# A change to a kernel

A Trainium2 kernel in raw Bass. Each change is traced through the code before it is run; then its result is given, and at the end why.

## The inputs

From the reference program:

~~~python
D_MODEL = 2048
BATCH = 1
SEQ = 256
DEPTH = 1
DEC_BATCH = 8
DEC_SEQ = 16
PAST_LEN = 256
CHUNK = 64
N_META = 16
H_ATT = 4
DQK_ATT = 128
DV_ATT = 256
H_M = 4
DQK_M = 128
DV_M = 256
D_FF = 4 * D_MODEL
N_BUCKETS = 32
MAX_DISTANCE = 128
Q_BLOCK = 128
M_BLOCK = 64
EPS = 1e-6
NEG = -1e30
ATT_QK = H_ATT * 2 * DQK_ATT
ATT_V = H_ATT * DV_ATT
M_QK = H_M * DQK_M
M_V = H_M * DV_M
N_IN = 2 * ATT_QK + ATT_V + 2 * M_QK + M_V + 2 * H_M + M_V
kernel_name = 'hymba_diffattn_mlstm_stream_step'
_drawn_inputs = setup_inputs
def setup_inputs(seed: int = 0) -> dict:
    key = jax.random.key(seed)
    ks = jax.random.split(key, 32)
    f32 = jnp.float32
    def nrm(k, shape, s):
        return s * jax.random.normal(k, shape, f32)
    return {
        'x_prompt': nrm(ks[0], (BATCH, SEQ, D_MODEL), 1.0),
        'x_sample': nrm(ks[1], (DEC_BATCH, DEC_SEQ, D_MODEL), 1.0),
        'cache_k': nrm(ks[2], (DEPTH, DEC_BATCH, PAST_LEN, H_ATT, 2 * DQK_ATT), 1.0),
        'cache_v': nrm(ks[3], (DEPTH, DEC_BATCH, PAST_LEN, H_ATT, DV_ATT), 1.0),
        'state_C': nrm(ks[4], (DEPTH, DEC_BATCH, H_M, DV_M, DQK_M), 1.0),
        'state_n': nrm(ks[5], (DEPTH, DEC_BATCH, H_M, DQK_M), 1.0),
        'state_m': nrm(ks[6], (DEPTH, DEC_BATCH, H_M), 1.0),
        'meta_tokens': nrm(ks[7], (N_META, D_MODEL), 1.0),
        'rel_bias': nrm(ks[8], (N_BUCKETS, H_ATT), 0.5),
        'norm1_g': 1.0 + nrm(ks[9], (DEPTH, D_MODEL), 0.02),
        'w_in': nrm(ks[10], (DEPTH, D_MODEL, N_IN), D_MODEL ** -0.5),
        'b_i': nrm(ks[11], (DEPTH, H_M), 0.1),
        'b_f': 3.0 + nrm(ks[12], (DEPTH, H_M), 0.1),
        'q_norm_g': 1.0 + nrm(ks[13], (DEPTH, DQK_ATT), 0.02),
        'k_norm_g': 1.0 + nrm(ks[14], (DEPTH, DQK_ATT), 0.02),
        'lambda_q1': nrm(ks[15], (DEPTH, DQK_ATT), 0.1),
        'lambda_k1': nrm(ks[16], (DEPTH, DQK_ATT), 0.1),
        'lambda_q2': nrm(ks[17], (DEPTH, DQK_ATT), 0.1),
        'lambda_k2': nrm(ks[18], (DEPTH, DQK_ATT), 0.1),
        'subln_g': 1.0 + nrm(ks[19], (DEPTH, DV_ATT), 0.02),
        'mnorm_g': 1.0 + nrm(ks[20], (DEPTH, M_V), 0.02),
        'w_out': nrm(ks[21], (DEPTH, D_MODEL, D_MODEL), D_MODEL ** -0.5),
        'norm2_g': 1.0 + nrm(ks[22], (DEPTH, D_MODEL), 0.02),
        'w_up': nrm(ks[23], (DEPTH, D_MODEL, D_FF), D_MODEL ** -0.5),
        'w_down': nrm(ks[24], (DEPTH, D_FF, D_MODEL), D_FF ** -0.5),
    }
def setup_inputs(seed=0):
    import zlib
    import numpy as np
    out = dict(_drawn_inputs(seed))
    spreads = {}
    factors = {'q_norm_g': 4.987, 'k_norm_g': 2.852, 'subln_g': 5.732, 'mnorm_g': 8.0, 'norm2_g': 3.436}
    for name, (base, spread) in spreads.items():
        noise = np.random.default_rng([zlib.crc32(name.encode()), seed]).standard_normal(out[name].shape)
        drawn = base * np.exp(spread * noise) if base else spread * noise
        out[name] = __import__('jax').numpy.asarray(drawn.astype(out[name].dtype))
    for name, factor in factors.items():
        out[name] = (out[name] * factor).astype(out[name].dtype)
    return out
~~~

## The kernel

This version passes the check below. Parts that the changes do not touch are left out, as marked.

~~~python
import math
from contextlib import ExitStack
import concourse.bass as bass
from concourse import mybir
P = 128
D = 2048
KT = D // P
SEQ, BD, TD, PAST, META = 256, 8, 16, 256, 16
CHUNK = 64
NH, DQ, DV = 4, 128, 256
DFF = 4 * D
NS = BD * TD
NPR = META + SEQ
TOK = NS + NPR
ROWS = (NS, P, P, NPR - 2 * P)
STARTS = (NPR, 0, P, 2 * P)
SAMPLE = slice(NPR, TOK)
LIVE = slice(META, TOK)
TAIL = ROWS[3]
KEYS = PAST + TD
ATTW = NH * 2 * DQ
N_MQ = 2 * ATTW + NH * DV
N_GATE = N_MQ + 2 * NH * DQ + NH * DV
N_MO = N_GATE + 2 * NH
EPS = 1e-6
NEG = -1e30
BUCKETS, MAXDIST = 32, 128
SPAN = 2 * NPR
RELMAX = NPR - 1
LAM_INIT = 0.8 - 0.6 * math.exp(0.0)
ATT_SCALE = DQ ** -0.5
QKEYS = (P + META, NPR)
F32 = mybir.dt.float32
F32R = mybir.dt.float32r
ALU = mybir.AluOpType
ACT = mybir.ActivationFunctionType
T_QK = 0
T_AV = 16
T_M = 24
T_HEADS = 42
T_OUT = 48
T_OUT2 = 56
STATE_LOADS = (41, 46, 49, 52)
T_MLP = 64
# ... lines 45 to 53 stand in the diff
    def __init__(self):
        self.of, self.count = {}, {}
    def add(self, key, bank):
        n = self.count.get(bank, 0)
        self.of[key] = (bank, n)
        self.count[bank] = n + 1
    def __getitem__(self, key):
        return self.of[key]
STEPS = [x for n in range(BD) for x in (("p", n // 2, n % 2), n)]
def is_stream(step):
    return isinstance(step, int)
def keys_of(step):
    return KEYS if is_stream(step) else QKEYS[step[2]]
def w_parts(step):
    if is_stream(step):
        return [(0, P), (P, P), (None, P)]
    nk = keys_of(step)
    return [(at, min(P, nk - at)) for at in range(0, nk, P)]
FIRST_PAIR, PER_PAIR, TILE_LATER = 4, 8, 4
BLOCKS_AT = (-4, -3, -2, -1)
STEP_AT = (("scores", 0), ("exp", 0), ("weights", 0), ("turn", 3), ("out", 4), ("osum", 4), ("oroot", 5), ("oturn", 7))
OUT_STEPS = ("osum", "oroot", "oturn")
HEAD_AT = (("rows", 0), ("decay", 0), ("scores", 1), ("expo", 1), ("ksw", 1), ("weigh", 3), ("cn", 4),
# ... lines 77 to 110 left out
        for what, at in HEAD_AT:
# ... lines 112 to 121 left out
Y_STARTS = (NPR, META, META + P)
# ... lines 123 to 137 left out
def plan_banks():
    u = Uses()
    u.add("g1", 4)
    for k in range(KT):
        u.add(("xT", k), k % 5)
# ... lines 143 to 192 left out
def build(nc, x_prompt, x_sample, cache_k, cache_v, state_C, state_n, state_m, meta_tokens, rel_bias, norm1_g,
# ... lines 194 to 199 left out
    with ctx:
# ... lines 201 to 212 left out
        a_hi = sb("a_hi", [P, KT, TOK], F32R)
        a_lo = sb("a_lo", [P, KT, TOK], F32R)
# ... lines 215 to 244 left out
        g1 = sb("g1", [P, KT])
# ... lines 246 to 264 left out
        with ExitStack() as s:
            xn = sb("xn", [P, 4, D], scope=s)
# ... lines 267 to 322 left out
        def S(name):
            if name not in names:
                names[name] = sem(name)
            return names[name]
# ... lines 327 to 339 left out
        def read_out(e, *keys):
            for key in keys:
                b, n = uses[key]
                e.wait_ge(free[b], n + 1)
# ... lines 344 to 367 left out
        def split_hi(e, pair, j, after=None):
            for q in range(4):
                slot = 2 * j + q // 2
                if isinstance(pair, int) and pair == 0 and j == 0 and q % 2 == 0:
                    e.wait_ge(S(f"w_first{slot}"), 16)
                else:
                    e.wait_ge(raw_landed[slot], 16 * pair + 16)
                if not (isinstance(pair, int) and pair == 0 and j == 0):
                    e.wait_ge(w_used, 8 * pair + 4 * j + q - 3)
                e.activation(w_hi[:, q], raw[:, slot, 4 * (q % 2):4 * (q % 2) + 4, :], ACT.Copy).then_inc(hi_ready, 1)
                if after:
                    after(q)
        def split_lo(e, pair, j, after=None):
            for q in range(4):
                slot = 2 * j + q // 2
                e.wait_ge(hi_ready, 8 * pair + 4 * j + q + 1)
                e.tensor_tensor(w_lo[:, q], raw[:, slot, 4 * (q % 2):4 * (q % 2) + 4, :],
                                w_hi[:, q].bitcast(F32), ALU.subtract).then_inc(lo_ready, 1)
                if after:
                    after(q)
        def mm_tile(e, pair, j, hi, lo, before=None, after=None, at=slice(0, TOK), used=None, each=None):
            for q in range(4):
                out = acc[j][:, at]
                if q == 0 and not (isinstance(pair, int) and pair == 0):
                    e.wait_ge(acc_free, (2 * pair + j if used is None else used) - 1)
                e.wait_ge(lo_ready, 8 * pair + 4 * j + q + 1)
                if before:
                    before(q)
                for kk in range(4):
                    k = 4 * q + kk
                    if each:
                        each(k)
                    e.matmul(out, w_hi[:, q, kk], hi[:, k, at], start=k == 0, stop=False, skip_group_check=True)
                    e.matmul(out, w_hi[:, q, kk], lo[:, k, at], start=False, stop=False, skip_group_check=True)
                    last = e.matmul(out, w_lo[:, q, kk], hi[:, k, at], start=False, stop=k == KT - 1,
                                    skip_group_check=True)
                last.then_inc(w_used, 1)
                if after:
                    after(q)
# ... lines 407 to 411 left out
        def mm_out(e, t, after=None):
            half, c = out_at(t)
            def free(k, r):
                if half == 0 and c == 0:
                    if r == 1:
                        read_out(e, ("o", STEPS[-1]))
# ... lines 418 to 421 left out
                elif c == 0:
                    read_out(e, *LAST_IN_BANK)
# ... lines 424 to 427 left out
            def products(q, r):
# ... lines 429 to 432 left out
                out, rows = out_banks(half, c)[r][:], slice(Y_STARTS[r], Y_STARTS[r] + P)
                e.matmul(out, a_hi[:, k, rows], hi_w, start=k % 8 == 0, stop=False, skip_group_check=True)
                e.matmul(out, a_hi[:, k, rows], lo_w, start=False, stop=False, skip_group_check=True)
                last = e.matmul(out, a_lo[:, k, rows], hi_w, start=False, stop=k % 8 == 7, skip_group_check=True)
# ... lines 437 to 441 left out
            for qs in joined or ((0,), (1,), (2,), (3,)):
# ... lines 443 to 447 left out
                if after:
                    for q in qs:
                        after(t, q)
# ... lines 451 to 460 left out
        def mm_down(e, g, c2, half, tail=False):
            def products(kq, q, r):
# ... lines 463 to 466 left out
                out, rows = down_banks[half][r][:], slice(Y_STARTS[r], Y_STARTS[r] + P)
                e.matmul(out, a_hi[:, k, rows], hi_w, start=k == 0, stop=False, skip_group_check=True)
                e.matmul(out, a_hi[:, k, rows], lo_w, start=False, stop=False, skip_group_check=True)
                last = e.matmul(out, a_lo[:, k, rows], hi_w, start=False, stop=k == KT - 1, skip_group_check=True)
                if k == KT - 1 and r < 2:
                    last.then_inc(S("y_summed"), 1)
                if r == 2:
                    last.then_inc(w_used, 1)
            for kq in range(4):
                pair, j = g * KT + 4 * c2 + (T_MLP // 2 + KT // 2 + 2 * half + kq // 2), kq % 2
                for qs in ((0,), (1,), (2, 3)) if tail and kq == 3 else ((0,), (1,), (2,), (3,)):
                    e.wait_ge(lo_ready, 8 * pair + 4 * j + qs[-1] + 1)
                    e.wait_ge(S("u_lo_made"), KT * g + (4 * kq + qs[-1] + 3))
                    for r in range(3):
                        for q in qs:
                            products(kq, q, r)
        def tile_done(e, pair, j, quarters=4):
            e.wait_ge(w_used, 8 * pair + 4 * j + quarters)
        n_mean, n_root = stage[:, 0:2], stage[:, 2:4]
        def pair_cols(u):
            return LIVE if u < 4 else slice(0, TOK)
        @block.gpsimd
        def _(e):
            def dma(out, in_, name):
                return e.dma_start(out, in_).then_inc(S(name), 16)
            e.memset(ident[:], 0.0).then_inc(S("consts"), 1)
            e.memset(ones[:], 1.0).then_inc(S("consts"), 1)
            e.wait_ge(S("consts"), 2)
            e.affine_select(out=ident[:], in_=ident[:], compare_op=ALU.not_equal, fill=1.0, base=0,
                            pattern=[[-1, P]], channel_multiplier=1).then_inc(S("consts"), 1)
            later = slice(4 * P, D)
            dma(xn[0:META, 1, later], meta_tokens[:, later], "x_small")
            e.wait_ge(S("tail_zero"), 2)
            dma(xn[0:TAIL, 3, later], x_prompt[0, 2 * P - META:SEQ, later], "x_small")
# ... lines 501 to 506 stand in the diff
                dma(g2[:], norm2_g[0].rearrange("(k p) -> p k", p=P), "params")
                dma(g_q[:], q_norm_g.rearrange("o p -> p o"), "params")
                dma(g_k[:], k_norm_g.rearrange("o p -> p o"), "params")
                dma(g_sub[:], subln_g[0].rearrange("(k p) -> p k", p=P), "params")
                dma(g_m[:], mnorm_g[0].rearrange("(k p) -> p k", p=P), "params")
                for n, l in enumerate((lambda_q1, lambda_k1, lambda_q2, lambda_k2)):
                    dma(lamv[:, n:n + 1], l.rearrange("o p -> p o"), "params")
                for h in range(NH):
                    dma(relb[BUCKETS * h:BUCKETS * (h + 1)], rel_bias[:, h:h + 1], "params")
                dma(gate_b[:, 0:1], b_i.rearrange("o h -> h o"), "params")
                dma(gate_b[:, 1:2], b_f.rearrange("o h -> h o"), "params")
                dma(m0[:], state_m[0].rearrange("b h -> h b"), "params")
                for h in range(NH):
                    dma(oh[BUCKETS * h:BUCKETS * (h + 1)], onehot, "params")
            read_out(e, "gates")
            dma(fpre[0:NH], gate8[NH:2 * NH], "f_moved")
            for h in range(NH):
                read_out(e, ("rb", h, 0), ("rb", h, 1))
                dma(bias_rows[h], rb_rows[:, h], "rb_out")
            e.wait_ge(S("x_squared"), 4)
            read_out(e, *[("xT", k) for k in range(KT)])
            read_out(e, "rstd")
            e.wait_ge(S("rb_out"), 16 * NH)
# ... lines 530 to 534 left out
            for h in range(NH):
# ... lines 536 to 538 left out
                for i in range(2):
                    dma(bias_p[:, h, i * QKEYS[0]:i * QKEYS[0] + QKEYS[i]],
                        bass.AP(tensor=bias_rows.tensor, offset=at - META - P * i,
# ... lines 542 to 554 left out
            read_out(e, "gcols")
# ... lines 556 to 562 left out
            read_out(e, *[("av", j) for j in range(8)])
# ... lines 564 to 566 left out
            dma(vp[2 * P:NPR], av_rows[0:TAIL, 3], "v_stored")
# ... lines 568 to 597 left out
            for h in range(NH):
                read_out(e, ("cn", h, 3))
# ... lines 600 to 602 left out
                for j in range(4):
                    rows = slice(32 * j, 32 * j + 32)
# ... lines 605 to 608 left out
                if h + 2 < NH:
                    read_out(e, ("hT", 0, h), ("hT", 1, h))
                    load_vo(h + 2, 0)
                    load_vo(h + 2, 1)
            read_out(e, "nout")
# ... lines 614 to 621 left out
            e.memset(st4[:, 4], 0.0).then_inc(S("u_lo_made"), 1)
            with e.Fori(0, GROUPS) as g:
                with e.Fori(0, KT // 2) as i:
                    for j in range(2):
                        e.wait_ge(S("u_hi_made"), KT * g + 2 * i + j + 1)
                        e.tensor_tensor(a_lo[:, bass.ds(2 * i + j, 1), LIVE], n_sq[:, j:j + 1, LIVE],
                                        a_hi[:, bass.ds(2 * i + j, 1), LIVE].bitcast(F32),
                                        ALU.subtract).then_inc(S("u_lo_made"), 1)
            for n, (r, c) in enumerate(Y_PLAN[:-3]):
                e.wait_ge(S("y_added"), Y_OUT + 12 * (GROUPS - 1) + n + 1)
                cs = slice(4 * c * P, 4 * (c + 1) * P)
                out = y_sample.rearrange("b t d -> (b t) d") if r == 0 else y_prompt[0, (r - 1) * P:r * P]
                dma(out[:, cs], y_rows[:, r, cs], "y_stored")
            e.wait_ge(S("y_stored"), 16 * (len(Y_PLAN) - 3))
            e.wait_ge(S("n_stored"), 32)
            e.wait_ge(S("m_stored"), 32)
            e.wait_ge(S("k_stored"), 16 * 8)
            e.wait_ge(S("C_stored"), 32 * NH)
            e.wait_ge(S("Cp_stored"), 64 * NH)
        @block.sync
        def _(e):
            xs, xp = x_sample.rearrange("b t d -> (b t) d"), x_prompt[0]
            for c in range(4):
# ... lines 645 to 652 stand in the diff
                e.dma_start(raw[:, c // 2, 4 * (c % 2):4 * (c % 2) + 4],
                            w_in[0, 4 * c * P:4 * (c + 1) * P, 0:P].rearrange("(k p) n -> p k n", p=P)).then_inc(landed, 16)
            load_tile(e, 0, 1, w_in[0], 0, P)
            with e.Fori(1, T_M // 2) as p:
                for j in range(2):
                    load_tile(e, p, j, w_in[0], 0, p * (2 * P) + P * j)
            def spill(tile):
                if T_M + 8 <= tile < T_OUT:
                    e.wait_ge(acc_free, tile + 1)
                    e.dma_start(mv_mo[tile - T_M - 8], stage[:, tile % 2]).then_inc(S(f"spilled{tile % 2}"), 16)
            def load_x(c):
                if c == 0:
                    e.wait_ge(S("mix_lo_made"), 8)
                cs = slice(4 * c * P, 4 * (c + 1) * P)
                e.dma_start(y_rows[:, 0, cs], xs[:, cs]).then_inc(S(f"x_back{c}"), 16)
                e.dma_start(y_rows[:, 1:3, cs], xp[:, cs].rearrange("(r p) n -> p r n", p=P)).then_inc(S(f"x_back{c}"), 16)
            def load_keys(b, i):
                if b:
                    e.wait_ge(S("blocks_turned"), 4 * (b - 1) + i + 1)
                for j in range(4):
                    e.dma_start(kc[32 * j:32 * j + 32, i].rearrange("p (x d) -> p x d", d=32),
                                bass.AP(tensor=cache_k.tensor, offset=(b * PAST + 2 * i) * ATTW + 32 * j,
                                        ap=[[8 * ATTW, 32], [P, 16], [1, 32]])).then_inc(S(f"kc_in{i}"), 16)
# ... lines 676 to 689 left out
            read_out(e, *[("xT", k) for k in range(KT)])
            read_out(e, "rstd")
# ... lines 692 to 697 left out
                load_tile(e, t // 2, t % 2, w_in[0], 0, col, behind=behind_load(t))
                spill(t - 3)
            for t in range(T_OUT, T_MLP):
                half, c = out_at(t)
                load_rows(e, t // 2, t % 2, w_out[0], (8 * half + 4 * (t % 2)) * P, 4 * c * P, behind=behind_load(t))
                spill(t - 3)
                if T_OUT + 2 <= t < T_OUT + 6:
                    load_x(t - T_OUT - 2)
            with e.Fori(0, GROUPS) as g:
                with e.Fori(0, KT // 2) as i:
                    for j in range(2):
                        load_tile(e, g * KT + i + T_MLP // 2, j, w_up[0], 0, g * D + i * (2 * P) + P * j)
                with e.Fori(0, 4) as c:
                    for kq in range(4):
                        load_rows(e, g * KT + 2 * c + (T_MLP // 2 + KT // 2 + kq // 2), kq % 2, w_down[0],
                                  g * D + kq * 4 * P, c * (4 * P))
            for r in range(3):
                e.wait_ge(S("y_added"), Y_OUT + 12 * GROUPS - 2 + r)
                cs = slice(12 * P, D)
                out = y_sample.rearrange("b t d -> (b t) d") if r == 0 else y_prompt[0, (r - 1) * P:r * P]
                e.dma_start(out[:, cs], y_rows[:, r, cs]).then_inc(S("y_stored_last"), 16)
            e.wait_ge(S("y_stored_last"), 48)
        @block.scalar
# ... lines 721 to 743 stand in the diff
                             accum_out=st4[0:ROWS[r], 0, r:r + 1]).then_inc(S("x_squared"), 1)
                e.wait_ge(S("x_squared"), r + 1)
            def rows_and_gates(r):
                square_rows(r)
                if r == 1:
                    e.wait_ge(S("gw_in"), 16)
                    e.wait_ge(S("gw_padded"), 1)
                    e.activation(gw_hi, gw_raw[:], ACT.Copy).then_inc(S("gw_hi_made"), 1)
            split_hi(e, 0, 1, after=rows_and_gates)
            e.wait_ge(S("x_mean"), 1)
            e.activation(st4[:, 2], st4[:, 1], ACT.Ln).then_inc(S("x_ln"), 1)
            e.wait_ge(S("x_ln"), 1)
            e.activation(st4[:, 3], st4[:, 2], ACT.Exp, scale=-0.5).then_inc(S("x_root"), 1)
            split_hi(e, 1, 0)
            def gate_work():
                for slot, what, n in GATE_PLAN:
                    yield slot
                    if what == "lam":
                        b = take(e, "lam")
                        taken(e.activation(lame[:], b[:, 0:2], ACT.Exp), "lam")
                    elif (what, n) == ("gate", 4):
                        e.wait_ge(S("f_abs"), 1)
                        e.activation(crow[0:NH], lf[0:NH], ACT.Exp, scale=-1.0).then_inc(S("f_exp"), 1)
# ... lines 767 to 774 left out
            for t in range(2, 8):
                split_hi(e, (t + 1) // 2, (t + 1) % 2, after=lambda q: side())
            side.finish()
            with e.Fori(4, T_AV // 2) as p:
                split_hi(e, p, 1)
                split_hi(e, p + 1, 0)
# ... lines 781 to 789 left out
            def qk_norm(t, q):
# ... lines 791 to 794 left out
                elif q == 2:
# ... lines 796 to 801 left out
                    read_out(e, ("n", u, 0), ("n", u, 1))
# ... lines 803 to 810 left out
            for t in range(T_AV, T_M):
                split_hi(e, (t + 1) // 2, (t + 1) % 2, after=lambda q: qk_norm(t, q))
            def att_work():
                for slot, what, n in ATT_PLAN:
# ... lines 815 to 829 left out
                    elif what == "turn":
# ... lines 831 to 837 left out
                        if len(wide) < len(parts):
# ... lines 839 to 841 left out
                            ins = e.activation(wT[0:TAIL, n % 2, 2], w[0:TAIL, x * P:(x + 1) * P], ACT.Copy)
# ... lines 843 to 858 left out
                    elif what == "oturn":
                        b = take(e, ("oT", step))
                        for half in range(2):
# ... lines 862 to 867 left out
                            else:
                                _, h, i = step
                                at = META + i * P
# ... lines 871 to 874 left out
            for t in range(T_M, T_HEADS):
                split_hi(e, (t + 1) // 2, (t + 1) % 2, after=lambda q: side())
            side.finish()
            def head_work():
                for slot, what, h in HEAD_PLAN:
                    yield slot
                    vo = None if what in ("take", "state_blocks") else mvo[:, h % 2]
                    if what == "rows":
                        if h == 0:
                            e.wait_ge(S("swm_made"), 1)
                        for half in range(2):
# ... lines 886 to 890 left out
                            ins = e.activation(v_rows[0:TAIL, 3, half * P:half * P + P], b[0:TAIL, 3 * P:4 * P],
                                               ACT.Copy)
                            taken(ins, (f"vn{half}", h))
                    elif what == "expo":
                        e.wait_ge(S("expo_pre"), h + 1)
                        for lo, hi_, r, n in ((0, P, 0, P), (P, EXPO_LATE, 1, P),
                                              (EXPO_LATE + P - META, EXPO_TAIL, 2, P),
                                              (EXPO_TAIL + P - TAIL, EXPO_TAIL + P, 3, TAIL)):
# ... lines 899 to 934 left out
                    elif what == "mix":
                        read_out(e, ("hT", 0, h), ("hT", 1, h))
                        e.wait_ge(w_used, 4 * (T_OUT - 1) + 3 + h // 2)
                        for x in range(2):
                            e.activation(a_hi[:, 8 + 2 * h + x, LIVE], m1[:, h + 4 * x, LIVE],
                                         ACT.Copy).then_inc(S("mix_hi_made"), 1)
                    elif what == "att_mix":
                        e.wait_ge(w_used, 4 * (T_OUT - 1) + h + 1)
                        read_out(e, *[("oT", a) for a in STEPS])
                        for k in range(4 * h, 4 * h + 4):
                            e.activation(a_hi[:, k, LIVE], zt[:, k, LIVE], ACT.Copy).then_inc(S("mix_hi_made"), 1)
            side = Side(head_work())
            for t in range(T_HEADS, T_OUT2):
                split_hi(e, (t + 1) // 2, (t + 1) % 2, after=lambda q: side())
            side.finish()
            def new_x(t, q):
# ... lines 951 to 959 left out
                for k in x2_due(t, q):
                    e.wait_ge(S("x2_turned"), k + 1)
                    e.activation(x2g_hi[:, k, LIVE], x2_bank(k)[:, LIVE], ACT.Copy,
# ... lines 963 to 966 left out
            for t in range(T_OUT2, T_MLP):
                split_hi(e, (t + 1) // 2, (t + 1) % 2, after=lambda q: new_x(t, q))
# ... lines 969 to 975 left out
            def split_up(g, first=False):
                e.wait_ge(w_used, 4 * PER_GROUP * g + 4 * T_MLP)
                def pair(i, after):
                    for j in range(2):
                        split_hi(e, g * KT + i + (T_MLP // 2 + j), 1 - j, after=after if j == 0 else None)
                        e.wait_ge(S("u_made"), KT * g + 2 * i + j + 1)
                        at = bass.ds(2 * i + j, 1)
                        e.activation(a_hi[:, at, LIVE], n_sq[:, j:j + 1, LIVE], ACT.Copy).then_inc(S("u_hi_made"), 1)
# ... lines 984 to 987 left out
            def split_down(g):
                with e.Fori(0, KT // 2) as i:
                    for j in range(2):
                        split_hi(e, g * KT + i + (T_MLP // 2 + KT // 2 + j), 1 - j)
# ... lines 992 to 995 left out
                split_down(g)
            split_up(GROUPS - 1)
            with e.Fori((T_END - KT) // 2, T_END // 2 - 1) as p:
                for j in range(2):
                    split_hi(e, p + j, 1 - j)
            split_hi(e, T_END // 2 - 1, 1)
            for x in range(2):
                e.wait_ge(S(f"ko_out{x}"), 16 * 4 * 4)
        @block.vector
        def _(e):
            tt, ts, stt = e.tensor_tensor, e.tensor_scalar, e.scalar_tensor_tensor
            e.memset(xn[:, 3, 0:4 * P], 0.0).then_inc(S("tail_zero"), 1)
            e.memset(xn[:, 3, 4 * P:D], 0.0).then_inc(S("tail_zero"), 1)
            e.memset(st4[:, 0], 1.0).then_inc(S("st_set"), 1)
            e.memset(eps_col[:], EPS).then_inc(S("st_set"), 1)
            e.memset(zt[:, 0:8, 0:META], 0.0).then_inc(S("z_set"), 1)
            b = take(e, "g1")
            taken(e.tensor_copy(g1[:], b[:, 0:KT]), "g1")
            read_out(e, "g1")
            def x_lo(ks):
                for k in ks:
                    b = take(e, ("xT", k))
# ... lines 1018 to 1025 stand in the diff
                    tt(gw_lo, gw_raw[:], gw_hi.bitcast(F32), ALU.subtract).then_inc(S("gw_lo_made"), 1)
            split_lo(e, 0, 1, after=gates_lo)
            e.wait_ge(S("x_squared"), 4)
            ts(st4[:, 1], st4[:, 0], 1.0 / D, EPS, ALU.mult, ALU.add).then_inc(S("x_mean"), 1)
            e.wait_ge(S("x_root"), 1)
            tt(st4[:, 2], st4[:, 3], st4[:, 3], ALU.mult).then_inc(S("x_nwt"), 1)
            e.wait_ge(S("x_nwt"), 1)
            tt(st4[:, 2], st4[:, 2], st4[:, 1], ALU.mult).then_inc(S("x_nwt"), 1)
            e.wait_ge(S("x_nwt"), 2)
            ts(st4[:, 2], st4[:, 2], -0.5, 1.5, ALU.mult, ALU.add).then_inc(S("x_nwt"), 1)
            e.wait_ge(S("x_nwt"), 3)
            tt(st4[:, 3], st4[:, 3], st4[:, 2], ALU.mult).then_inc(S("x_nwt"), 1)
            e.wait_ge(S("x_nwt"), 4)
            e.wait_ge(S("consts"), 3)
            for r in range(4):
                last = ts(diag[:, r], ident[:], st4[:, 3, r:r + 1], None, ALU.mult)
            last.then_inc(S("diag_made"), 1)
            b = take(e, "rstd")
            taken(e.tensor_copy(rstd_x[:], b[:, 0:TOK]), "rstd")
            read_out(e, "rstd")
            def scaled(p, j, out, scale=None, at=slice(0, TOK)):
                tile_done(e, p, j)
                a, r = (x.rearrange("p (o t) -> p o t", o=1) for x in (acc[j][:, at], rstd_x[:, at]))
# ... lines 1049 to 1053 left out
            scaled(0, 0, zt[:, 0:1], at=LIVE)
            split_lo(e, 1, 0)
            scaled(0, 1, zt[:, 1:2], at=LIVE)
# ... lines 1057 to 1064 left out
            def gate(n):
                if n == 0:
                    b = take(e, "gates")
                    low = slice(GATE_LO, GATE_LO + 2 * NH)
# ... lines 1069 to 1071 left out
                    read_out(e, "gates")
# ... lines 1073 to 1105 left out
                elif n == 17:
# ... lines 1107 to 1112 left out
                    e.tensor_copy(cols16[0:TAIL, 3], psum16[0:TAIL, 3])
                    taken(e.tensor_copy(cols16[0:TAIL, 7], psum16[0:TAIL, 7]), "gcols")
            def gate_work():
                for slot, what, n in GATE_PLAN:
# ... lines 1117 to 1123 left out
                    elif what == "lam":
                        read_out(e, "lam")
# ... lines 1126 to 1133 left out
            for t in range(2, 8):
                def after(q):
                    if q == 3:
                        scaled(t // 2, t % 2, zt[:, t:t + 1], at=LIVE)
                    side()
                split_lo(e, (t + 1) // 2, (t + 1) % 2, after=after)
            side.finish()
            with e.Fori(4, 6) as p:
                for j in range(2):
                    split_lo(e, p + j, 1 - j)
# ... lines 1144 to 1155 left out
            with e.Fori(6, T_AV // 2) as p:
                for j in range(2):
                    split_lo(e, p + j, 1 - j)
# ... lines 1159 to 1183 left out
            def take_av(n):
                b = take(e, ("av", n))
                cs = slice(n * P, (n + 1) * P)
                e.tensor_copy(av_rows[:, 0:3, cs], b[:, 0:3 * P].rearrange("p (r n) -> p r n", n=P))
                taken(e.tensor_copy(av_rows[0:TAIL, 3, cs], b[0:TAIL, 3 * P:4 * P]), ("av", n))
            e.wait_ge(acc_free, T_AV)
            e.wait_ge(S("rows_out"), 32)
            read_out(e, "gcols")
            e.wait_ge(S("av_padded"), 1)
            n_low(0)
            for t in range(T_AV, T_M):
                split_lo(e, (t + 1) // 2, (t + 1) % 2, after=lambda q: qk_norm(t, q))
# ... lines 1196 to 1202 left out
            def scores(n, b):
# ... lines 1204 to 1215 left out
                read_out(e, ("s", b, 0), ("s", b, 1))
# ... lines 1217 to 1293 left out
            def tile_out(t, q):
                if t < T_OUT and q == 3:
                    j, i = t % 2, t - T_M
                    if i < 8:
                        scaled(t // 2, j, m1[:, i:i + 1], scale=None if i < NH else DQ ** -0.5,
                               at=LIVE if live_only(t) else slice(0, TOK))
                    else:
                        if i >= 10:
                            e.wait_ge(S(f"spilled{j}"), 16 * (i // 2 - 4))
                        scaled(t // 2, j, stage[:, j:j + 1], at=LIVE if live_only(t) else slice(0, TOK))
# ... lines 1304 to 1318 left out
            def stream(first, last, side):
                for t in range(first, last):
                    def after(q):
# ... lines 1322 to 1325 left out
                    split_lo(e, (t + 1) // 2, (t + 1) % 2, after=after)
                side.finish()
            stream(T_M, T_HEADS, side)
            def decay(h):
# ... lines 1330 to 1334 left out
                tt(expo[:, P:2 * P - META], c[:, META:P], gmask[:, 0, META:P], ALU.add)
                e.tensor_copy(expo[:, 2 * P - META:EXPO_LATE], c[:, P:NPR])
                late = EXPO_LATE + P - META
                tt(expo[:, late:late + P], c[:, P:2 * P], gmask[:, 0], ALU.add)
                e.tensor_copy(expo[:, late + P:EXPO_TAIL], c[:, 2 * P:NPR])
                tt(expo[0:TAIL, EXPO_TAIL + P - TAIL:], c[0:TAIL, 2 * P:NPR], gmask[0:TAIL, 0, 0:TAIL],
# ... lines 1341 to 1345 left out
            def weigh(h):
# ... lines 1347 to 1349 left out
                late, tail = expo[:, EXPO_LATE + P - META:EXPO_TAIL], expo[0:TAIL, EXPO_TAIL + P - TAIL:]
                tt(late, late, sx[:, 128:272], ALU.mult)
                taken(tt(tail, tail, sx[0:TAIL, 272:288], ALU.mult), ("sx", h))
                sy = take(e, ("sy", h))
                taken(tt(expo[:, P:EXPO_LATE], expo[:, P:EXPO_LATE], sy[:, META:NPR], ALU.mult), ("sy", h))
            def state_keys(h):
                read_out(e, ("kn", h))
# ... lines 1357 to 1365 left out
            def h_mean(h):
                if h:
                    read_out(e, *[("num", x, h - 1) for x in range(3)])
# ... lines 1369 to 1407 left out
            def enter():
# ... lines 1409 to 1417 left out
                e.memset(v_rows[0:TAIL, 3, DV:DVX], 1.0)
                e.memset(q_iw[:], 0.0)
                e.memset(expo[:, EXPO_LATE:EXPO_LATE + P - META], 0.0)
# ... lines 1421 to 1429 left out
                read_out(e, "nT")
            def head_work():
                for slot, what, h in HEAD_PLAN:
# ... lines 1433 to 1436 left out
                    elif what == "att_mix":
                        for k in range(4 * h, 4 * h + 4):
                            e.wait_ge(S("mix_hi_made"), k + 1)
                            tt(a_lo[:, k, LIVE], zt[:, k, LIVE], a_hi[:, k, LIVE].bitcast(F32),
                               ALU.subtract).then_inc(S("mix_lo_made"), 1)
                    elif what == "rows":
# ... lines 1443 to 1448 left out
                        taken(ts(k_swp[0:TAIL, 2], b[0:TAIL, 3 * P:4 * P], cols[0:TAIL, 1, 3, h:h + 1], None, ALU.mult),
# ... lines 1450 to 1469 left out
                    elif what == "gate":
                        e.wait_ge(S("og_made"), h + 1)
                        for x in range(2):
                            b = take(e, ("hT", x, h))
                            ins = stt(m1[:, h + 4 * x, LIVE], b[:, LIVE], g_m[:, 2 * h + x:2 * h + x + 1],
                                      vo[:, 2 + x, LIVE], ALU.mult, ALU.mult)
                            taken(ins, ("hT", x, h))
                    elif what == "mix":
                        read_out(e, ("hT", 0, h), ("hT", 1, h))
                        for x in range(2):
                            k = 8 + 2 * h + x
                            e.wait_ge(S("mix_hi_made"), k + 1)
                            tt(a_lo[:, k, LIVE], m1[:, h + 4 * x, LIVE], a_hi[:, k, LIVE].bitcast(F32),
# ... lines 1483 to 1489 left out
            def new_x(t, q):
                for k in x2_due(t, q):
                    e.wait_ge(S("x2_hi_made"), k + 1)
                    stt(x2g_lo[:, k, LIVE], x2_bank(k)[:, LIVE], g2[:, k:k + 1], x2g_hi[:, k, LIVE].bitcast(F32),
                        ALU.mult, ALU.subtract).then_inc(S("x2_lo_made"), 1)
            for t in range(T_OUT2, T_MLP):
                def after(q):
                    new_x(t, q)
                    tile_out(t, q)
                split_lo(e, (t + 1) // 2, (t + 1) % 2, after=after)
# ... lines 1500 to 1502 left out
            def first_up(q):
# ... lines 1504 to 1509 left out
                elif q == 3:
# ... lines 1511 to 1519 left out
                    e.tensor_copy(rstd_x[:, LIVE], bank[0][:, LIVE]).then_inc(S("rstd2_ready"), 1)
                    e.wait_ge(S("rstd2_ready"), 1)
            def up(g, first=False):
                def pair(i, after):
                    for j in range(2):
                        t = KT * g + 2 * i + j
                        split_lo(e, g * KT + i + (T_MLP // 2 + j), 1 - j, after=after if j == 0 else None)
                        tile_done(e, g * KT + i + T_MLP // 2, j)
                        tt(n_t[:, LIVE], acc[j][:, LIVE], rstd_x[:, LIVE], ALU.mult).then_inc(acc_free, 1)
                        e.wait_ge(acc_free, KT * g + 2 * i + (T_OUT + j + 1))
                        e.wait_ge(S("u_lo_made"), t + 1)
                        stt(n_sq[:, j, LIVE], n_t[:, LIVE], 0.0, n_t[:, LIVE], ALU.max,
# ... lines 1532 to 1536 left out
            def down(g, c2, half, last):
                for kq in range(4):
                    at = 4 * c2 + (T_MLP // 2 + KT // 2 + 2 * half + kq // 2)
                    if not (last and kq == 3):
                        split_lo(e, g * KT + at + kq % 2, 1 - kq % 2)
# ... lines 1542 to 1554 left out
                with e.Fori(0, 2) as c2:
                    for half in range(2):
                        down(g, c2, half, False)
            up(GROUPS - 1)
            with e.Fori(0, 1) as c2:
                for half in range(2):
                    down(GROUPS - 1, c2, half, False)
            with e.Fori(1, 2) as c2:
                for half in range(2):
                    down(GROUPS - 1, c2, half, half == 1)
        @block.tensor
        def _(e):
            def mm(out, lhsT, rhs, start, stop):
                return e.matmul(out, lhsT, rhs, start=start, stop=stop, skip_group_check=True)
            def turn(key, blocks):
                b = fill(e, key)
                for at, src in blocks:
                    k, m = src.shape[0], src.shape[1]
                    last = e.transpose(b[0:m, at:at + k], src, ident[0:k, 0:k])
                filled(last, key)
            def row_blocks(tile):
                return [(r * P, tile[:, STARTS[r]:STARTS[r] + ROWS[r]]) for r in range(4)]
            e.wait_ge(S("consts"), 3)
# ... lines 1578 to 1583 stand in the diff
                    filled(last, ("xT", k))
            def keep_busy(products):
# ... lines 1586 to 1600 stand in the diff
            for k in range(KT):
                w = gw[:, GATE_W * k:GATE_W * k + P]
                mm(gates[:, 0:TOK], w, a_hi[:, k], k == 0, False)
                last = mm(gates[:, 0:TOK], w, a_lo[:, k], False, k == KT - 1)
                if k == KT // 2 - 1:
                    e.wait_ge(S("diag_made"), 1)
                    b = fill(e, "rstd")
                    for r in range(4):
                        ins = mm(b[:, STARTS[r]:STARTS[r] + ROWS[r]], ones[:], diag[:, r, 0:ROWS[r]], True, True)
                    filled(ins, "rstd")
            filled(last, "gates")
            def gate_work():
                for slot, what, n in GATE_PLAN:
                    yield slot
                    if what == "lam":
                        e.wait_ge(S("lam_prod"), 1)
                        b = fill(e, "lam")
                        filled(mm(b[:, 0:2], ones[:], lamp[:], True, True), "lam")
                    elif what == "rb":
                        e.wait_ge(S("rb_b_made"), 1)
                        for h in range(NH):
                            rows = slice(BUCKETS * h, BUCKETS * (h + 1))
                            b = fill(e, ("rb", h, n))
                            filled(mm(b[:, 0:NPR], rb_b[rows], oh[rows, NPR * n:NPR * (n + 1)], True, True), ("rb", h, n))
                    elif n == 17:
                        e.wait_ge(S("rows_exp"), 3)
                        b = fill(e, "gcols")
                        for x, at in enumerate((NPR, META, META + P)):
# ... lines 1629 to 1635 left out
            for t in range(2, 8):
                mm_tile(e, t // 2, t % 2, a_hi, a_lo, at=LIVE, after=lambda q: side())
            side.finish()
            with e.Fori(4, T_AV // 2) as p:
                for j in range(2):
                    mm_tile(e, p, j, a_hi, a_lo)
# ... lines 1642 to 1661 left out
            for t in range(T_AV, T_M):
                mm_tile(e, t // 2, t % 2, a_hi, a_lo, after=lambda q: qk_sums(t, q))
            def scores(n, b):
                if is_stream(b):
                    e.wait_ge(S("blocks_turned"), 4 * b + 4)
                for c in range(2):
# ... lines 1668 to 1675 left out
                    else:
                        _, h, i = b
                        hc, q0 = 2 * h + c, META + i * P
# ... lines 1679 to 1687 left out
            def out(n, b):
                o = fill(e, ("o", b))
                read_out(e, ("w", b))
                parts = w_parts(b)
                if is_stream(b):
                    e.wait_ge(S(f"vc_in{b % 2}"), 64 * (b // 2 + 1))
                    for x, (at, width) in enumerate(parts):
                        for h in range(NH):
                            cs = slice(h * DV, (h + 1) * DV)
                            v = av_rows[:, 0, cs] if at is None else vc[:, b % 2, x, cs]
# ... lines 1698 to 1705 left out
            def turn_out(n, b):
                read_out(e, ("o", b))
# ... lines 1708 to 1723 left out
            for t in range(T_M, T_HEADS):
                mm_tile(e, t // 2, t % 2, a_hi, a_lo, at=LIVE if live_only(t) else slice(0, TOK), after=lambda q: side())
            side.finish()
            def numerators(h):
                read_out(e, ("vn0", h), ("vn1", h), ("sx", h), ("sy", h))
# ... lines 1729 to 1744 left out
            def turn_heads(h):
                read_out(e, *[("num", x, h) for x in range(3)])
                for x in range(2):
                    turn(("hT", x, h), [(at, h_rows[:, r, x * P:(x + 1) * P])
                                        for r, at in enumerate((NPR, META, META + P))])
            def new_state(h):
                e.wait_ge(S("k_sw_made"), h + 1)
                banks = [fill(e, ("cn", h, i)) for i in range(4)]
                for half in range(2):
                    for i in range(4):
                        rows = slice(32 * i, 32 * i + 32)
# ... lines 1756 to 1765 left out
            def head_work():
                for slot, what, h in HEAD_PLAN:
# ... lines 1768 to 1777 left out
                    elif what == "scores":
# ... lines 1779 to 1782 left out
                        filled(mm(b[0:TAIL, 272:288], k[:, 256:272], q[:, 256:272], True, True), ("sx", h))
                        b = fill(e, ("sy", h))
                        filled(mm(b[:, META:NPR], k[:, 0:128], q[:, META:272], True, True), ("sy", h))
# ... lines 1786 to 1793 left out
                    elif what == "nout":
                        read_out(e, ("cp", NH - 1))
# ... lines 1796 to 1798 left out
            for t in range(T_HEADS, T_OUT):
                mm_tile(e, t // 2, t % 2, a_hi, a_lo, at=LIVE if live_only(t) else slice(0, TOK), after=lambda q: side())
            for t in range(T_OUT, T_OUT2):
                mm_out(e, t, after=lambda t, q: side())
# ... lines 1803 to 1812 left out
            for t in range(T_OUT2, T_MLP):
                mm_out(e, t, after=new_x)
# ... lines 1815 to 1821 left out
            def up_pair(g, i, afters=(None, None), first=False):
                for j in range(2):
                    mm_tile(e, g * KT + i + T_MLP // 2, j, x2g_hi, x2g_lo, each=x2_there if first and j == 0 else None,
                            at=LIVE, after=afters[j], used=KT * g + 2 * i + (T_OUT + j))
# ... lines 1826 to 1853 left out
def prompt_mask():
    import numpy as np
    pos = np.arange(NPR)
    chunk = np.where(pos < META, -1, (pos - META) // CHUNK)
    m = np.where(chunk[None, :] <= chunk[:, None], 0.0, NEG).astype(np.float32)
    return m[META:META + 2 * P].reshape(2, P, NPR)
# ... lines 1860 to 1868 left out
INS = ['x_prompt', 'x_sample', 'cache_k', 'cache_v', 'state_C', 'state_n', 'state_m', 'meta_tokens', 'rel_bias',
       'norm1_g', 'w_in', 'b_i', 'b_f', 'q_norm_g', 'k_norm_g', 'lambda_q1', 'lambda_k1', 'lambda_q2', 'lambda_k2',
       'subln_g', 'mnorm_g', 'w_out', 'norm2_g', 'w_up', 'w_down']
OUTS = [(1, SEQ, D), (BD, TD, D), (1, 1, NPR, NH, 2 * DQ), (1, 1, NPR, NH, DV), (1, 1, NH, DV, DQ),
# ... lines 1873 to 1891 left out
~~~

## The check

Each version is built for the chip and then run in the instruction-level simulator with its race detector on. The run must end, and the outputs must be finite and agree with the reference within bounds. A version can fail by a data race, a semaphore race, a deadlock, NaN or inf, wrong values, a read of memory that it has not written, or a refusal by the build. The simulator fills memory that was never written with NaN and refuses most reads of bytes that still belong to an earlier tile. The race detector takes semaphore waits and drains, with what follows from them, as order. Queue order serves between TensorE's matmuls and transposes, except in the row-tile case below; on another engine it does not order a compute instruction's write after an earlier compute instruction's read, whatever the distance. It also counts as data races, when nothing orders them, two engines on one PSUM bank and 32-partition quadrant, reads included; two matmuls from different row tiles of one tiling mode into one bank and quadrant; and two Pool instructions in which different Q7 cores both read or both write the same 16 partitions, the cores being counted from each operand's start partition. A wait on an engine's compute instruction covers its earlier compute instructions. Most reads of SBUF or PSUM bytes last written under another tensor's name are refused, padding included.

## Change 1, to the kernel above

~~~diff
--- before.py
+++ after.py
@@ -45,9 +45,8 @@
 GROUPS = 4
 PER_GROUP = 2 * KT
 T_END = T_MLP + GROUPS * PER_GROUP
-X_TURNED = (range(8, 12), range(12, 16), (), ())
-X_AHEAD, X_LATER = range(0, 4), (range(4, 8), range(8, 12), range(12, 16), ())
-X_PIECES = (6, 3, 3, 3)
+X_CHUNKS = (range(0, 4), range(4, 8), range(8, 12), range(12, 16))
+X_PIECES, X_ROWS = (3, 1, 3, 1), (3, 2, 0, 2)
 X_HALF = (P - META) // 2
 GATE_W, GATE_LO = 64, 32
 class Uses:
@@ -501,6 +500,7 @@
             e.memset(gw[:].bitcast(F32), 0.0).then_inc(S("gw_padded"), 1)
             e.tensor_copy(ones_r[:], ones[:]).then_inc(S("ones_r_made"), 1)
             e.wait_ge(S("x_in3"), 16 * X_PIECES[3])
+            e.wait_ge(S("x_rows3"), 16 * X_ROWS[3])
             with nc.allow_non_contiguous_dma("small parameters, one element per partition"):
                 dma(gw_raw[:],
                     w_in[0, :, N_GATE:N_MO].rearrange("(k p) n -> p k n", p=P), "gw_in")
@@ -645,8 +645,10 @@
                 cs, there = slice(4 * c * P, 4 * (c + 1) * P), S(f"x_in{c}")
                 if c == 0:
                     e.dma_start(xn[0:META, 1, cs], meta_tokens[:, cs]).then_inc(there, 16)
-                if c != 2:
-                    e.dma_start(xn[:, 0, cs], xs[:, cs]).then_inc(there, 16)
+                if c == 2:
+                    e.dma_start(xn[:, 2, cs], xp[P - META:2 * P - META, cs]).then_inc(there, 16)
+                    e.dma_start(xn[META:P, 1, cs], xp[0:P - META, cs]).then_inc(there, 16)
+                e.dma_start(xn[:, 0, cs], xs[:, cs]).then_inc(there, 16)
                 if c == 0:
                     e.dma_start(xn[META:META + X_HALF, 1, cs], xp[0:X_HALF, cs]).then_inc(there, 16)
                 landed = raw_landed[c // 2] if c % 2 else S(f"w_first{c // 2}")
@@ -721,23 +723,27 @@
         def _(e):
             e.preload_act_table_set("natural_log_exp_and_others")
             e.dma_start(g1_rows[:], norm1_g[0].rearrange("(k p) -> k p", p=P)).then_inc(S("g1_in"), 16)
-            for c in range(4):
-                cs = slice(4 * c * P, 4 * (c + 1) * P)
-                e.dma_start(xn[:, 2, cs], x_prompt[0, P - META:2 * P - META, cs]).then_inc(S(f"x_in{c}"), 16)
-                at = 0 if c else X_HALF
-                e.dma_start(xn[META + at:P, 1, cs], x_prompt[0, at:P - META, cs]).then_inc(S(f"x_in{c}"), 16)
-                if c == 2:
-                    e.dma_start(xn[:, 0, cs], x_sample.rearrange("b t d -> (b t) d")[:, cs]).then_inc(S("x_in2"), 16)
+            def load_x_rows(c):
+                cs, at = slice(4 * c * P, 4 * (c + 1) * P), 0 if c else X_HALF
+                e.dma_start(xn[:, 2, cs], x_prompt[0, P - META:2 * P - META, cs]).then_inc(S(f"x_rows{c}"), 16)
+                e.dma_start(xn[META + at:P, 1, cs], x_prompt[0, at:P - META, cs]).then_inc(S(f"x_rows{c}"), 16)
                 if c == 0:
                     e.wait_ge(S("tail_zero"), 1)
-                    e.dma_start(xn[0:TAIL, 3, cs], x_prompt[0, 2 * P - META:SEQ, cs]).then_inc(S("x_in0"), 16)
-            read_out(e, "g1")
+                    e.dma_start(xn[0:TAIL, 3, cs], x_prompt[0, 2 * P - META:SEQ, cs]).then_inc(S("x_rows0"), 16)
+            load_x_rows(0)
+            e.wait_ge(S("x_rows0"), 16 * X_ROWS[0])
+            load_x_rows(1)
             def x_hi(ks):
                 for k in ks:
                     b = take(e, ("xT", k))
                     e.activation(a_hi[:, k], b[:, 0:TOK], ACT.Copy, scale=g1[:, k:k + 1]).then_inc(S("x_hi_made"), 1)
-            x_hi(X_AHEAD)
-            split_hi(e, 0, 0, after=lambda q: x_hi(X_LATER[q]))
+            def first_tile(q):
+                if q == 0:
+                    read_out(e, "g1")
+                x_hi(X_CHUNKS[q])
+                if q == 0:
+                    load_x_rows(3)
+            split_hi(e, 0, 0, after=first_tile)
             e.wait_ge(S("st_set"), 2)
             def square_rows(r):
                 e.activation(gz[0:ROWS[r], 0:D], xn[0:ROWS[r], r], ACT.Square,
@@ -1018,8 +1024,7 @@
                     e.wait_ge(S("x_hi_made"), k + 1)
                     taken(stt(a_lo[:, k], b[:, 0:TOK], g1[:, k:k + 1], a_hi[:, k].bitcast(F32), ALU.mult, ALU.subtract),
                           ("xT", k))
-            x_lo(X_AHEAD)
-            split_lo(e, 0, 0, after=lambda q: x_lo(X_LATER[q]))
+            split_lo(e, 0, 0, after=lambda q: x_lo(X_CHUNKS[q]))
             def gates_lo(q):
                 if q == 2:
                     e.wait_ge(S("gw_hi_made"), 1)
@@ -1578,6 +1583,8 @@
             def turn_x(ks):
                 for k in ks:
                     e.wait_ge(S(f"x_in{k // 4}"), 16 * X_PIECES[k // 4])
+                    if X_ROWS[k // 4]:
+                        e.wait_ge(S(f"x_rows{k // 4}"), 16 * X_ROWS[k // 4])
                     b = fill(e, ("xT", k))
                     for r in (1, 2, 3, 0):
                         last = e.transpose(b[:, STARTS[r]:STARTS[r] + P], xn[:, r, k * P:(k + 1) * P], ident[:])
@@ -1586,15 +1593,16 @@
                 for n in range(products):
                     e.matmul(acc[1][:], ones[:], ones[:].rearrange("p (o n) -> p o n", o=1).to_broadcast([P, 4, P]),
                              start=True, stop=True, skip_group_check=True)
-            keep_busy(4)
+            keep_busy(3)
             e.wait_ge(S("g1_in"), 16)
             turn("g1", [(0, g1_rows[:])])
-            turn_x(range(0, 4))
-            keep_busy(2)
-            e.wait_ge(S("x_small"), 32)
-            turn_x(range(4, 8))
-            x_there = lambda q: read_out(e, *[("xT", 4 * q + x) for x in range(4)])
-            mm_tile(e, 0, 0, a_hi, a_lo, at=LIVE, before=x_there, after=lambda q: turn_x(X_TURNED[q]))
+            turn_x(X_CHUNKS[0])
+            def next_chunk(q):
+                if q == 0:
+                    e.wait_ge(S("x_small"), 32)
+                if q < 3:
+                    turn_x(X_CHUNKS[q + 1])
+            mm_tile(e, 0, 0, a_hi, a_lo, at=LIVE, each=lambda k: read_out(e, ("xT", k)), after=next_chunk)
             mm_tile(e, 0, 1, a_hi, a_lo, at=LIVE)
             e.wait_ge(S("gw_lo_made"), 1)
             gates = fill(e, "gates")
~~~

### Trace

1. Hunks in order.
 - Constants: `X_TURNED`, `X_AHEAD`, `X_LATER` go. `X_CHUNKS` (four ranges of four k), `X_PIECES = (3, 1, 3, 1)` and `X_ROWS = (3, 2, 0, 2)` come.
 - Pool: an added wait on `x_rows3` before the parameter DMAs.
 - SP: for c == 2 it loads `xn[:, 2]` and `xn[META:P, 1]`, and it now loads `xn[:, 0]` for every c, all on `x_in{c}`.
 - ACT: row DMAs move to `load_x_rows` on `x_rows{c}` for c = 0, 1, 3. `read_out(e, "g1")` moves into `first_tile`. `x_hi` runs one chunk per quarter.
 - DVE: `x_lo(X_CHUNKS[q])` after each quarter of `split_lo(e, 0, 0)`.
 - PE: `turn_x` also waits on `x_rows`, `keep_busy` goes from 4+2 to 3, chunks 1 to 3 are turned after quarters 0 to 2, and the gate on `xT` becomes per k.

2. DMA counts on `x_in`. For c=0 SP issues the meta rows, `xn[:, 0]` and the X_HALF piece: 3, so 48. For c=1 only `xn[:, 0]`: 16. For c=2 `xn[:, 2]`, `xn[META:P, 1]` and `xn[:, 0]`: 48. For c=3 one: 16. These equal `X_PIECES` exactly, and ACT no longer increments these names, so each wait needs the full total and a partial DMA cannot satisfy it.

3. DMA counts on `x_rows`. `load_x_rows(0)` issues two DMAs plus the tail: 48. `load_x_rows(1)` and `load_x_rows(3)` issue two each: 32. Chunk 2 has none, and `if X_ROWS[k // 4]` skips that wait. All match `X_ROWS`.

4. Is every byte of `xn` written before the transposes?
 - Slot 0: SP, all four chunks.
 - Slot 1, partitions 16 to 127: in chunk 0 SP writes 16..71 from prompt rows 0..55, and ACT, with at=56, writes 72..127 from rows 56..111. Chunks 1 and 3 are whole on ACT with at=0, chunk 2 is whole on SP.
 - Slot 1, partitions 0 to 15: chunk 0 by SP, columns from 512 on by Pool under `x_small`.
 - Slot 2: rows 112..239 give 128 partitions, ACT for chunks 0, 1, 3 and SP for 2.
 - Slot 3: DVE zeroes it. ACT waits `tail_zero` 1 before the chunk 0 tail, and Pool waits 2 before the later tail.
 The pieces are disjoint and complete, with source and destination shapes equal.

5. Does PE wait for all of them? For k in 0..3 it waits `x_in0` 48 and `x_rows0` 48. The latter covers the memset, because ACT waited on it before the tail DMA. Before k=4, `next_chunk(0)` waits `x_small` 32, both Pool DMAs, of which the tail's follows `tail_zero` 2. For k in 8..11 it waits `x_in2` 48, and for k in 12..15 `x_in3` 16 and `x_rows3` 32. The Trainium skill's DMA page says a DMA's data has landed only at its full increment; every wait here is at the full sum.

6. Could the moved g1 wait expose ACT reading `g1` too early? `x_hi(X_CHUNKS[0])` is the first reader on ACT, and `if q == 0: read_out(e, "g1")` precedes it. The DVE copy's release on bank 4 (use 0) meets that count. The quarter-0 `w_hi` activation before it does not touch g1. No exposure.

7. PSUM banks of `xT`: k % 5, with g1 as use 0 of bank 4. After quarter 0, PE fills xT4 in bank 4 as use 1, after g1 is released, and xT5, 6, 7 in banks 0, 1, 2 as use 1, after xT0, 1, 2 are released. Those releases are DVE's `taken`, which follows `e.wait_ge(S("x_hi_made"), k + 1)`, so ACT's read of the bank is over too. PE has also passed `each(0..3)`. For xT8 (bank 3) the previous user is xT3, and for xT9 (bank 4) xT4. The last, xT15 in bank 0, follows xT10. The bodies of `fill` and `take` are left out; their use is unchanged.

8. Deadlock over the first trip? ACT quarter 0 makes `w_hi` 0 (`hi_ready` 1), then takes xT0..3. PE produced these before `mm_tile`, needing only chunk 0 DMAs, g1 and `consts`. DVE quarter 0 sees `hi_ready` 1, sets `lo_ready` 1, then runs x_lo 0..3 as ACT finishes each. PE passes `lo_ready` 1, then `each(0)`..`each(3)`, then turns 4..7. Nothing in that chain needs a later chunk.

9. Middle trip: ACT quarter 1 makes `w_hi` 1 on weight arrival alone, since pair 0, j 0 skips `w_used`. It then waits on xT4, which PE turns after quarter 0. DVE quarter 1 needs `hi_ready` 2, which is before ACT's block. PE needs `lo_ready` 2 and then releases of xT4..7. Each party waits only on work already reachable. Chunk 1 needs `x_rows1`, which ACT issues before `split_hi`, after `x_rows0` reaches 48, which its own three DMAs supply.

10. Last trip: xT12..15 need `x_rows3`, issued by ACT after x_hi of 0..3 and before quarter 1, so not behind anything PE must do later. `next_chunk(3)` turns nothing, as `q < 3` says; `X_CHUNKS[4]` is never indexed. Pool's `x_rows3` 32 also arrives; its `x_small` DMAs are issued before that wait, so PE's wait on them has no cycle.

11. Are `a_hi` and `a_lo` ordered for PE per k? `read_out(("xT", k))` waits for DVE's release of k, attached to the `a_lo` write, and DVE had waited for the `a_hi` write. The call stands before the three matmuls of k. All 16 were waited on by the time the `gates` products read every k.

12. Weights: later `split_hi(0, 1)` waits `w_used` 1 + q, and PE increments it once per quarter before `after(q)`. Unchanged values, so `w_hi` and `w_lo` reuse stays ordered.

13. `square_rows` on ACT reads all of `xn`, including SP's and Pool's pieces, though ACT does not wait on `x_in` directly. Its `x_hi(12..15)` took banks that PE filled after every `x_in`, `x_rows` and `x_small` wait, so order follows transitively. The removed ACT DMAs carried no other wait than `tail_zero`, which stays.

14. `keep_busy` drops products only; it writes `acc[1]`, and `mm_tile(0, 1)` starts that bank afresh with start at k=0 on the same engine. Transposes between the quarters of tile 0 go to the xT banks. Where `acc` lies is left out, but transposes were interleaved with that tile before as well, through `X_TURNED`, and no bank assignment alters.

15. Build: three new semaphore names, `x_rows0`, `x_rows1`, `x_rows3`, against the 256 on the core, of which some are reserved; the full tally cannot be formed from the printed lines. The new DMAs are plain same-dtype copies from SP and ACT. `cs, at = slice(...), 0 if c else X_HALF` parses as intended. No printed line still uses a removed constant.

16. Forecast: no fault was found. The riskiest new access is PE's transposes of chunk 2 and 3 data whose loading moved between queues; `X_PIECES`/`X_ROWS` with the two waits in `turn_x` close it. The next riskiest, the quarter-by-quarter chain, closes because ACT and DVE produce a quarter's weights before waiting on its chunk. The version is expected to pass.

Verdict before the run: it passes the check (chance of passing: 91 in 100).

### Result

The version passed the check. It also gave the right result on a Trainium2 chip.

## Why change 1 passed

A near version failed with a semaphore race:

~~~text
SemaphoreRace: Pool (I-59) waits for semaphore $121 x_in0 >= 32, which can be met by SP (I-396) (incremented it to 16), SP (I-397) (incremented it to 32) and also by Activation (I-1018) (incremented it to 80), Activation (I-1020) (incremented it to 96): on hardware the wait may pass after either.
~~~

From that version to this one:

~~~diff
--- before.py
+++ after.py
@@ -47,5 +47,5 @@
 T_END = T_MLP + GROUPS * PER_GROUP
 X_CHUNKS = (range(0, 4), range(4, 8), range(8, 12), range(12, 16))
-X_PIECES = (6, 3, 3, 3)
+X_PIECES, X_ROWS = (3, 1, 3, 1), (3, 2, 0, 2)
 X_HALF = (P - META) // 2
 GATE_W, GATE_LO = 64, 32
@@ -495,5 +495,4 @@
                             pattern=[[-1, P]], channel_multiplier=1).then_inc(S("consts"), 1)
             later = slice(4 * P, D)
-            e.wait_ge(S("x_in0"), 16 * 2)
             dma(xn[0:META, 1, later], meta_tokens[:, later], "x_small")
             e.wait_ge(S("tail_zero"), 2)
@@ -502,4 +501,5 @@
             e.tensor_copy(ones_r[:], ones[:]).then_inc(S("ones_r_made"), 1)
             e.wait_ge(S("x_in3"), 16 * X_PIECES[3])
+            e.wait_ge(S("x_rows3"), 16 * X_ROWS[3])
             with nc.allow_non_contiguous_dma("small parameters, one element per partition"):
                 dma(gw_raw[:],
@@ -726,11 +726,11 @@
             def load_x_rows(c):
                 cs, at = slice(4 * c * P, 4 * (c + 1) * P), 0 if c else X_HALF
-                e.dma_start(xn[:, 2, cs], x_prompt[0, P - META:2 * P - META, cs]).then_inc(S(f"x_in{c}"), 16)
-                e.dma_start(xn[META + at:P, 1, cs], x_prompt[0, at:P - META, cs]).then_inc(S(f"x_in{c}"), 16)
+                e.dma_start(xn[:, 2, cs], x_prompt[0, P - META:2 * P - META, cs]).then_inc(S(f"x_rows{c}"), 16)
+                e.dma_start(xn[META + at:P, 1, cs], x_prompt[0, at:P - META, cs]).then_inc(S(f"x_rows{c}"), 16)
                 if c == 0:
                     e.wait_ge(S("tail_zero"), 1)
-                    e.dma_start(xn[0:TAIL, 3, cs], x_prompt[0, 2 * P - META:SEQ, cs]).then_inc(S("x_in0"), 16)
+                    e.dma_start(xn[0:TAIL, 3, cs], x_prompt[0, 2 * P - META:SEQ, cs]).then_inc(S("x_rows0"), 16)
             load_x_rows(0)
-            e.wait_ge(S("x_in0"), 16 * (X_PIECES[0] - 1))
+            e.wait_ge(S("x_rows0"), 16 * X_ROWS[0])
             load_x_rows(1)
             def x_hi(ks):
@@ -1584,4 +1584,6 @@
                 for k in ks:
                     e.wait_ge(S(f"x_in{k // 4}"), 16 * X_PIECES[k // 4])
+                    if X_ROWS[k // 4]:
+                        e.wait_ge(S(f"x_rows{k // 4}"), 16 * X_ROWS[k // 4])
                     b = fill(e, ("xT", k))
                     for r in (1, 2, 3, 0):
~~~

The easiest place to break was the counting of chunk loads that two queues issue. In this version SP alone increments `x_in{c}` and ACT alone increments `x_rows{c}`, and every printed wait on either name asks for the full sum: `16 * X_PIECES[k // 4]` (48, 16, 48, 16) and `16 * X_ROWS[k // 4]` (48, 32, none, 32). No other set of increments can meet such a wait.

In the near version ACT's row loads also incremented `x_in0`, up to 96 with `X_PIECES[0]` at 6. Pool's `e.wait_ge(S("x_in0"), 16 * 2)` asked for 32, which the message says SP's two DMAs or ACT's could meet. The rule comes from the message. The Trainium skill's DMA page gives the hardware ground: DMAs in flight that share a semaphore can fill a wait with each other's completions. The differing lines rename ACT's increments, delete Pool's partial wait, and turn ACT's own `16 * (X_PIECES[0] - 1)`, 80 out of 96 and likely exposed in the same way, into `16 * X_ROWS[0]`, 48 of 48. The pass also ran correctly on the chip.

The trace in hindsight. The forecast was right. Steps 2, 3 and 5 decided it: the sums 3, 1, 3, 1 and 3, 2, 0, 2 match the constants, and step 5 names the full-increment rule. Step 2's "ACT no longer increments these names" is one part of what separates this version from the near one; the deletion of Pool's partial wait is another. Two steps overstate, without effect on the verdict. Step 16 says that the loading of chunk 2 and 3 data moved between queues, but only chunk 2's did; chunk 3's stayed on SP and ACT, and ACT's part is only issued later and counted on `x_rows3`. Step 13 says that `square_rows` reads all of `xn`, but in slot 3 it reads only the first `ROWS[3]`, 16, partitions. Steps 7 and 14 rest on left-out lines (`fill`, `take`, the place of `acc`) and say so; step 15 leaves the semaphore tally open. The pass settles those doubts for this build, the deadlock chain of steps 8 to 10 included.

To carry over. When loads are spread over several DMA queues, list for each semaphore every queue that increments it, and check that each increment a wait does not count is ordered after the wait or after the increments it counts; a partial count that leaves out an increment ordered after neither names no particular DMA.
